# A change to a kernel

A Trainium2 kernel in Tile. Each change is traced through the code before it is run; then its result is given, and at the end why.

## The inputs

From the reference program:

~~~python
D_MODEL = 1024
BATCH = 1
SEQ = 256
DEPTH = 1
CHUNK = 64
Q_BLOCK = 128
SB_HEADS = 8
SB_HEAD_DIM = 64
SB_WIDTH = SB_HEADS * SB_HEAD_DIM
RW_HEADS = 8
RW_HEAD_DIM = 64
RW_WIDTH = RW_HEADS * RW_HEAD_DIM
W_LORA = 64
A_LORA = 64
G_LORA = 128
GN_EPS = RW_HEAD_DIM * 1e-5
N_BRANCH = 2
SB_COLS = 3 * SB_WIDTH
RW_COLS = 3 * RW_WIDTH + W_LORA + A_LORA + G_LORA
GATE_COLS = N_BRANCH * D_MODEL
IN_COLS = SB_COLS + RW_COLS + GATE_COLS
D_FF = ((8 * D_MODEL + 3 * 256 - 1) // (3 * 256)) * 256
RMS_EPS = 1e-6
MEM_LEN = 256
ATT_WIDTH = D_MODEL // 2
HEAD_DIM = 64
N_ATT_HEADS = ATT_WIDTH // HEAD_DIM
CONV_WIDTH = D_MODEL - ATT_WIDTH
CONV_K = 3
DILATED_PATTERNS = ((128, 1), (512, 4), (2048, 16))
N_MEM_HEADS = 4
MEM_HEAD_DIM = D_MODEL // N_MEM_HEADS
D_FF_2 = 4 * D_MODEL
NORM_EPS = 1e-6
NEG_INF = -1e30
IN_COLS_2 = 3 * ATT_WIDTH + 3 * CONV_WIDTH
_drawn_inputs = setup_inputs
def setup_inputs(seed=0):
    out = dict(first_inputs(seed))
    for name, value in second_inputs(seed + 1).items():
        if name != "x":
            out[name + "_2"] = value
    return out
def setup_inputs(seed=0):
    import zlib
    import numpy as np
    out = dict(_drawn_inputs(seed))
    spreads = {}
    factors = {'lnx_b': 4.558,
     'g_mix_2': 6.088,
     'g_attn_out_2': 8.0,
     'g_conv_out_2': 8.0,
     'g_xattn_2': 8.0,
     'g_mem_2': 8.0,
     'g_mlp_2': 7.439,
     'g_final_2': 2.725}
    for name, (base, spread) in spreads.items():
        noise = np.random.default_rng([zlib.crc32(name.encode()), seed]).standard_normal(out[name].shape)
        drawn = base * np.exp(spread * noise) if base else spread * noise
        out[name] = __import__('jax').numpy.asarray(drawn.astype(out[name].dtype))
    for name, factor in factors.items():
        out[name] = (out[name] * factor).astype(out[name].dtype)
    return out
~~~

## The kernel

This version passes the check below. Parts that the changes do not touch are left out, as marked.

~~~python
import math
from contextlib import ExitStack
import concourse.bass as bass
import concourse.tile as tile
from concourse import mybir
from concourse._compat import with_exitstack
F32 = mybir.dt.float32
F32R = mybir.dt.float32r
BF16 = mybir.dt.bfloat16
AF = mybir.ActivationFunctionType
ALU = mybir.AluOpType
AX = mybir.AxisListType
PSUM = bass.MemoryType.PSUM
DRAM = bass.MemoryType.DRAM
P = 128
T = 256
D = 1024
KC = D // P
KS = 4
FFN_FIRST = [("w_ffn_gate", 0), ("w_ffn_up", 0), ("w_ffn_gate", 1), ("w_ffn_up", 1)]
SW = KS * 256
AHEAD = 3
HD = 64
NH = 8
NP = NH // 2
CH = 64
FF = 2816
NEG = -1e30
EPS = 1e-6
PHASE = 192
GN_EPS = HD * 1e-5
VECS = [
# ... lines 33 to 37 left out
VOFF = {}
# ... lines 39 to 42 left out
NVEC = _o
CONSTS = [
# ... lines 45 to 48 left out
COFF = {}
# ... lines 50 to 53 left out
NCST = _o
NRES = COFF["eyeT"][0]
WEIGHTS = {
# ... lines 57 to 61 left out
}
def slabs(rows, cols, width=256):
    out, off, per = [], 0, SW // width
    for c in range(0, cols, width):
        for k in range(0, rows // P, per):
            m = min(per, rows // P - k)
            out.append((off, k, m, c))
            off += P * m * width
    return out
def width(name):
    return 256 if len(WEIGHTS[name]) < 3 else WEIGHTS[name][2]
def blocks(name):
    return -(-(WEIGHTS[name][0] // P) // (SW // width(name)))
class Net:
    def __init__(self, ctx, tc, io):
# ... lines 77 to 82 left out
        pool = lambda name, bufs=1, **k: ctx.enter_context(tc.tile_pool(name=name, bufs=bufs, **k))
        self.keep = pool("keep")
        self.cst = self.keep.tile([P, NRES], F32, name="cst")
        self.vec = self.keep.tile([P, NVEC], F32, name="vec")
        self.small = self.keep.tile([P, 8], F32, name="small")
        self.ones = self.keep.tile([P, P], F32, name="ones")
        self.pr = pool("wraw", 3)
        self.ph = pool("whi", 4)
        self.pl = pool("wlo", 4)
        acts = pool("acts")
        self.shift(acts, PHASE)
        self.xh = acts.tile([P, KC, T], F32R, name="xh")
        self.xl = acts.tile([P, KC, T], F32R, name="xl")
        self.zh = acts.tile([P, NP, T], F32R, name="zh")
        self.zl = acts.tile([P, NP, T], F32R, name="zl")
    def shift(self, pool, bytes_):
        t = pool.tile([P, bytes_ // 4], F32, name="shift")
        self.nc.gpsimd.memset(t[:, 0:1], 0.0)
    def psum(self, ctx, **bufs):
        for k, b in bufs.items():
            p = ctx.enter_context(self.tc.tile_pool(name=f"{k}{b}", bufs=b, space=PSUM, reuse_waits="tile"))
            setattr(self, "p" + k, p)
    def c(self, name):
        o, n = COFF[name]
        return self.cst[:, o:o + n]
    def load_c(self, pool, name):
        o, w = COFF[name]
        t = pool.tile([P, w], F32, name=name)
        self.nc.scalar.dma_start(t, self.io["cst"][:, o:o + w])
        return t
    def v(self, name, i):
        o = VOFF[name] + i
        return self.vec[:, o:o + 1]
    def _chain(self, ins):
        if self.last_table is not None:
            self.tc.add_manual_dep(
                ins.ins, self.last_table.name,
                mybir.DependencyInfo(mybir.DependencyClass.NoSync, mybir.DependencyReason.DATA),
                reason="table order")
        self.last_table = ins.ins
    def table(self, name):
        self._chain(self.nc.scalar.preload_act_table_set(name))
    def act(self, out, in_, func, **k):
        self._chain(self.nc.scalar.activation(out, in_, func, **k))
    def weave(self, steps):
        self.side = iter(steps)
    def unweave(self):
        for _ in self.side:
            pass
        self.side = None
    def plan(self, *items):
        for name, groups in items:
            self.queue += [(name, g * blocks(name) + b) for g in groups for b in range(blocks(name))]
    def plan_together(self, *groups, then=()):
        for b in range(blocks(groups[0][0])):
            if b == 1:
                self.plan(*then)
            self.queue += [(name, g * blocks(name) + b) for name, g in groups]
    def fetch(self, ahead):
        while self.queue and len(self.ready) < ahead:
            name, i = self.queue.pop(0)
            self.ready.append((name, i, self.slab(name, i)))
    def slab(self, name, i):
# ... lines 146 to 148 left out
        raw = self.pr.tile([P, SW], F32, tag="wraw", name="wraw")
        hi = self.ph.tile([P, SW], F32R, tag="whi", name="whi")
        lo = self.pl.tile([P, SW], F32R, tag="wlo", name="wlo")
        nc.sync.dma_start(raw[:, :w], self.io[name][off:off + P * w].rearrange("(p n) -> p n", p=P))
        nc.scalar.copy(hi[:, :w], raw[:, :w])
        nc.vector.tensor_sub(lo[:, :w], raw[:, :w], hi[:, :w].bitcast(F32))
# ... lines 155 to 157 left out
    def group(self, name, g, xh, xl, tok=False, ps=None):
        ps = self.bank() if ps is None else ps
        for b in range(blocks(name)):
            self.block(ps, name, g, b, xh, xl, tok)
        return ps
    def together(self, groups, xh, xl, between=None):
        banks = [self.bank() for _ in groups]
        for b in range(blocks(groups[0][0])):
            if b == 1 and between is not None:
                between()
            for ps, (name, g) in zip(banks, groups):
                self.block(ps, name, g, b, xh, xl, False)
        return banks
    def tokens(self, name, g, xh, xl):
        banks = [self.bank().rearrange("p c t -> p (c t)") for _ in range(2)]
        per, count = blocks(name), WEIGHTS[name][0] // P
        for b in range(per):
            hi, lo, k0, m = self.next_slab(name, g * per + b)
            for t, ps in enumerate(banks):
                tt = slice(t * P, (t + 1) * P)
                for k in range(m):
                    kk = k0 + k
# ... lines 180 to 183 left out
    def next_slab(self, name, i):
        if self.side is not None:
            next(self.side, None)
        self.fetch(AHEAD)
        which, j, slab = self.ready.pop(0)
        assert (which, j) == (name, i), (which, j, name, i)
        return slab
    def bank(self):
        return self.pmm.tile([P, 2, T], F32, tag="mm", name="mm")
    def block(self, ps, name, g, b, xh, xl, tok):
# ... lines 194 to 198 left out
        for c in range(cols):
            cc = slice(c * P, (c + 1) * P)
            for k in range(m):
                for t, (w, a) in enumerate(((hi, xh), (hi, xl), (lo, xh))):
# ... lines 203 to 210 left out
    def ax(self, name):
        return self.pax.tile([P, 512], F32, tag="ax", name=name)
    def sx(self, name):
        return self.psx.tile([P, 512], F32, tag="sx", name=name)
    def zz(self, name):
        return self.pzz.tile([P, 2, 512], F32, tag="zz", name=name)
    def mm(self, out, lhsT, rhs, start=True, stop=True):
        self.nc.tensor.matmul(out, lhsT, rhs, start=start, stop=stop, skip_group_check=True)
    def split(self, src, hi, lo):
        self.nc.scalar.copy(hi, src)
        self.nc.vector.tensor_sub(lo, src, hi.bitcast(F32))
    def rstd(self, pool, src, width, tag, turned=False):
        return self.rstd_sum(pool, [self.squares(pool, src)], width, tag, turned=turned)
    def sumsq(self, pool, s, acc):
        sq = pool.tile([P, 2, T], F32, tag="t2", name="sq", bufs=self.t2)
        self.nc.scalar.activation(sq, s, AF.Square)
        if acc is None:
            return sq
        a2 = pool.tile([P, 2, T], F32, tag="t2", name="sqa", bufs=self.t2)
        self.nc.vector.tensor_add(a2, acc, sq)
        return a2
    def turns(self, ps):
        for i in range(4):
            self.nc.tensor.transpose(ps[:, T + i % 2 * P:T + (i % 2 + 1) * P], self.c("ident"), self.c("ident"))
    def rstd_sum(self, pool, parts, width, tag, square=None, turned=False):
# ... lines 236 to 240 left out
        lg = pool.tile([P, T], F32, tag="t1", name="lg", bufs=1)
        r = pool.tile([P, T], F32, tag=tag, name=tag)
        self.act(lg, ps[:, :T], AF.Ln, bias=self.eps, scale=1.0 / width)
        self.act(r, lg, AF.Exp, scale=-0.5)
        if square is not None:
            self.act(square, lg, AF.Exp, scale=-1.0)
        return r
    def rstd_tok(self, pool, parts, width, square=None, out=None):
        pr = self.ax("rtok")
        for i, p in enumerate(parts):
            for t in range(2):
                self.mm(pr[:, t:t + 1], p[:, t * P:(t + 1) * P], self.ones[:, 0:1],
                        start=i == 0 and t == 0)
        rt = pool.tile([P, 2], F32, name="rt") if out is None else out
        self.act(rt, pr[:, 0:2], AF.Ln, bias=self.eps, scale=1.0 / width)
        if square is not None:
            self.act(square, rt, AF.Exp, scale=-1.0)
        self.act(rt, rt, AF.Exp, scale=-0.5)
        return rt
    def scaled(self, src, gname, hi, lo, first=0):
        for i, s in enumerate(src, first):
            for j in range(2):
                k, g = 2 * i + j, self.v(gname, 2 * i + j)
                self.nc.scalar.activation(hi[:, k, :], s[:, j, :], AF.Copy, scale=g)
                self.nc.vector.scalar_tensor_tensor(lo[:, k, :], s[:, j, :], g, hi[:, k, :].bitcast(F32),
                                                    op0=ALU.mult, op1=ALU.subtract)
    def squares(self, pool, src):
        acc = None
        for s in src:
            acc = self.sumsq(pool, s, acc)
        return self.folded(acc)
    def halves(self, pool, s):
        sq = self.sumsq(pool, s, None)
        return [sq[:, 0, :], sq[:, 1, :]]
    def folded(self, acc):
        self.nc.vector.tensor_add(acc[:, 0, :], acc[:, 0, :], acc[:, 1, :])
        return acc[:, 0, :]
    def normed(self, pool, src, r, gname, hi, lo):
        for i, s in enumerate(src):
            h = pool.tile([P, 2, T], F32, tag="t2", name="nh", bufs=self.t2)
            for j in range(2):
                self.nc.vector.scalar_tensor_tensor(
                    h[:, j, :], s[:, j, :], self.v(gname, 2 * i + j), r, op0=ALU.mult, op1=ALU.mult)
            self.split(h, hi[:, 2 * i:2 * i + 2, :], lo[:, 2 * i:2 * i + 2, :])
def staggered(count, *stages, apart=1):
    n = len(stages)
    for s in range(count + n - 1):
        for k, stage in zip(range(n - 1, -1, -1), stages):
            if 0 <= s - k < count:
                stage(s - k)
        for _ in range(apart):
            yield
def pair(t):
    return t.rearrange("p (o t) -> p o t", o=1).to_broadcast([P, 2, T])
def pairs(t):
    return [t[:, i:i + 2, :] for i in range(0, t.shape[1], 2)]
@with_exitstack
def network(ctx, tc, io, out):
# ... lines 299 to 326 left out
    tmp = ctx.enter_context(tc.tile_pool(name="tmp", bufs=1, reuse_waits="tile"))
    n.psum(ctx, mm=4, ax=4)
    res = ctx.enter_context(tc.tile_pool(name="res", bufs=1, reuse_waits="tile"))
    n.x = res.tile([P, KC, T], F32, name="x")
    nc.scalar.dma_start(n.x.rearrange("p c t -> p (c t)"), io["x"])
    with ExitStack() as mid:
        mem = mid.enter_context(tc.tile_pool(name="mem", bufs=1, reuse_waits="tile"))
        kT = [mem.tile([P, KC, T], F32R, name=f"kT{i}") for i in range(2)]
        vm = [mem.tile([P, 2, D], F32R, name=f"vm{i}") for i in range(2)]
        with tc.tile_pool(name="wide", bufs=1, reuse_waits="tile") as wide:
# ... lines 337 to 346 left out
def first(n):
    nc, tc = n.nc, n.tc
    with ExitStack() as ctx:
        tmp = ctx.enter_context(tc.tile_pool(name="tmp1", bufs=1))
# ... lines 351 to 353 left out
        one = ctx.enter_context(tc.tile_pool(name="one", bufs=1))
        n.shift(one, 608)
        s4 = ctx.enter_context(tc.tile_pool(name="s4", bufs=14))
        dr = ctx.enter_context(tc.tile_pool(name="dr", bufs=1, space=DRAM))
        n.shift(ctx.enter_context(tc.tile_pool(name="gap", bufs=1)), 640)
        def S(name, *shape):
            return s4.tile([P, *(shape or (NP, T))], F32, tag="s4", name=name)
        def B(name, *shape):
            return b4.tile([P, *(shape or (NP, T))], F32, tag="b4", name=name)
        xin = [S("x0"), S("x1")]
        for i in range(2):
            nc.sync.dma_start(xin[i].rearrange("p c t -> p (c t)"), n.io["x"][:, i * 1024:(i + 1) * 1024])
            n.fetch(1)
        nc.scalar.dma_start(n.vec, n.io["vec"])
# ... lines 368 to 370 left out
        xg = start.enter_context(tc.tile_pool(name="xg", bufs=1))
        gh = xg.tile([P, KC, T], F32R, name="gh")
        gl = xg.tile([P, KC, T], F32R, name="gl")
# ... lines 374 to 381 left out
        omu = one.tile([P, 14], F32, name="omu")
        o = VOFF["mu_rw"]
        nc.vector.tensor_scalar(omu, n.vec[:, o:o + 14], -1.0, 1.0, op0=ALU.mult, op1=ALU.add)
        oka = one.tile([P, NP], F32, name="oka")
        o = VOFF["k_a"]
        nc.vector.tensor_scalar(oka, n.vec[:, o:o + NP], -1.0, 1.0, op0=ALU.mult, op1=ALU.add)
        pad = [one.tile([P, 2, 272], F32, tag="pad", name=f"pad{i}", bufs=2) for i in range(2)]
# ... lines 389 to 393 left out
        def shifted(g, dst, d0, scale=None, swapped=False):
# ... lines 395 to 398 left out
            t = pad[g % 2]
            out = dst[:, d0:d0 + 2, :]
            y = tmp.tile([P, 2, T], F32, tag="c2", name="y", bufs=3) if swapped else out
            for c in range(2):
# ... lines 403 to 416 left out
        shifted(0, xs, 0, r)
        nc.sync.dma_start(n.cst, n.io["cst"][:, :NRES])
        nc.sync.dma_start(lora, n.io["lora"])
        nc.sync.dma_start(gup, n.io["g_up"])
        nc.sync.dma_start(w0b, n.io["w0"].rearrange("(o f) -> o f", o=1).to_broadcast([P, 512]))
        kf = S("k")
        shifted(1, kf, 0, r)
# ... lines 424 to 426 left out
        b4 = ctx.enter_context(tc.tile_pool(name="b4", bufs=8))
# ... lines 428 to 430 left out
        for h in range(2):
            ps = n.ax("wraw")
            n.mm(ps, xs[0:64, 0, h * P:(h + 1) * P], lora[0:64, :])
            wr = tmp.tile([P, 512], F32, tag="c2", name="wr", bufs=3)
# ... lines 435 to 454 left out
        EP = s4.tile([P, 4 * NP, CH + 1], F32, tag="rv", name="EP", bufs=3)
        nc.vector.memset(EP[:, :, 0:1], 1.0)
        EN = S("EN")
# ... lines 458 to 472 left out
        pend = one.tile([P, NP, 4], F32, name="pend")
# ... lines 474 to 477 left out
        for i in range(2):
            ps = n.ax("kss")
            ksq = tmp.tile([P, 2, T], F32, tag="c2", name="ksq", bufs=3)
            nc.scalar.activation(ksq, kk[:, 2 * i:2 * i + 2, :], AF.Square)
            n.mm(ps, n.c("blk"), ksq)
            cl = tmp.tile([P, 2, T], F32, tag="c2", name="cl", bufs=3)
# ... lines 484 to 487 left out
        AR = [S(f"AR{h}", NP, 2, P) for h in range(2)]
# ... lines 489 to 501 left out
        KB = [S(f"KB{h}", NP, 2, 2, CH) for h in range(2)]
        RX = [S(f"R{h}", NP, 2, P) for h in range(2)]
        BK = [S(f"BK{h}", NP, 2, P) for h in range(2)]
# ... lines 505 to 520 left out
        rT, vT = (s4.tile([P, NP, T], F32, tag="rv", name=k, bufs=3) for k in "rv")
# ... lines 522 to 533 left out
                                    n.c("ident"))
            nc.scalar.copy(Vt[:, h, :, :], ps.rearrange("p (j s) -> p j s", j=NP))
        bon = S("bon")
        for j in range(NP):
            nc.vector.scalar_tensor_tensor(bon[:, j, :], rT[:, j, :], n.v("r_k", j), k2[:, j, :],
                                           op0=ALU.mult, op1=ALU.mult)
        gb = S("gb")
        for i in range(2):
            ps = n.ax("bonus")
            n.mm(ps, n.c("blk"), bon[:, 2 * i:2 * i + 2, :])
            ps = ps.rearrange("p (c t) -> p c t", c=2)
            for c in range(2):
                nc.vector.tensor_mul(keep(gb[:, 2 * i:2 * i + 2, :], c), keep(ps, c),
                                     swap(vT[:, 2 * i:2 * i + 2, :], c))
        for j in range(NP):
            nc.vector.scalar_tensor_tensor(gb[:, j, :], gb[:, j, :], n.v("lnx_b", j), gT[:, j, :],
                                           op0=ALU.add, op1=ALU.mult)
            nc.scalar.activation(gT[:, j, :], gT[:, j, :], AF.Copy, scale=n.v("lnx_w", j))
        park = dr.tile([2, P, NP * T], F32, name="park")
        flat = lambda t: t.rearrange("p j c -> p (j c)")
        nc.sync.dma_start(park[0], flat(gT))
        nc.sync.dma_start(park[1], flat(gb))
        MG = [[S(f"MG{h}{q}", NP, 2, P) for q in range(2)] for h in range(2)]
        Y0 = S("Y0")
        scrM = dr.tile([2, NH, 4, 32, 32], F32, name="scrM")
        both = lambda c: n.c(c).rearrange("p (o x) -> p o x", o=1).to_broadcast([P, 2, 2 * P])
        for h in range(2):
            for q in range(2):
                pn = [n.ax("mgnh") for _ in range(2)]
                for i in range(2):
                    for c in range(2):
                        cc = slice(64 * c, 64 * c + 64)
                        for r_ in range(2):
                            rr = slice(64 * r_, 64 * r_ + 64)
                            o = pn[r_][:, i * T:(i + 1) * T].rearrange("p (a s) -> p a s", a=2)[:, :, cc]
                            n.mm(o, KB[h][rr, 2 * q + i, c].rearrange("p k s -> p (k s)"),
                                 AR[h][rr, 2 * q + i, :, cc], start=i == 0 and c == 0)
                nh = []
                for r_ in range(2):
                    ps = pn[r_].rearrange("p (i x) -> p i x", i=2)
                    nc.vector.tensor_mul(MG[h][q][:, r_:NP:2].rearrange("p i a s -> p i (a s)"), ps,
                                         both("wmask"))
                    nh.append(tmp.tile([P, 2, 2, P], F32, tag="c2", name="nhm", bufs=3))
                    nc.vector.tensor_mul(nh[r_].rearrange("p i a s -> p i (a s)"), ps, both("kmask"))
                for b in range(4):
                    bb = slice(32 * b, 32 * b + 32)
                    nc.sync.dma_start(scrM[h, 4 * q:4 * q + 4, b].rearrange("u i t -> i u t"),
                                      MG[h][q][bb, :, 0, bb])
                psn = [n.sx("nv") for _ in range(2)]
                halves = [(i, r_, slice(64 * r_, 64 * r_ + 64)) for i in range(2) for r_ in range(2)]
                for i, r_, rr in halves:
                    n.mm(psn[i][:, rr], nh[r_][:, i, 0, :], Vt[:, h, 2 * q + i, rr], start=r_ == 0)
                for i, r_, rr in halves:
                    n.mm(psn[i][rr, P:2 * P], Vt[:, h, 2 * q + i, rr], nh[r_][:, i, 1, :], start=False)
                for i in range(2):
                    j = 2 * q + i
                    nc.scalar.copy(RX[h][:, j, 1, :], psn[i][:, 0:P])
                    nc.scalar.copy(Y0[:, j, h * P:(h + 1) * P], psn[i][:, P:2 * P])
        qs, ks, vs_ = B("qs"), B("ks"), B("vs", 2, 512)
        for g in range(2):
            ps = n.group("w_sb", g, n.xh, n.xl)
            nc.scalar.activation(qs[:, 2 * g:2 * g + 2, :], ps, AF.Copy, scale=HD ** -0.5)
        for g in range(2):
            ps = n.group("w_sb", 2 + g, n.xh, n.xl)
            nc.scalar.copy(ks[:, 2 * g:2 * g + 2, :], ps)
        def sb_v(g):
            ps = n.group("w_sb", 4 + g, n.xh, n.xl, tok=True)
            nc.vector.tensor_copy(vs_[:, :, g * 256:(g + 1) * 256], ps)
        Q = s4.tile([P, 2, 528], F32, tag="rv", name="Q", bufs=3)
        qf = Q.rearrange("p g x -> p (g x)")
        for e in range(2):
            nc.sync.dma_start(qf[64 * e:64 * e + 64, :1024], scrM.rearrange("h u b i t -> (h u b) (i t)"))
        nc.vector.memset(qf[:, 0:1024:33], 1.0)
        diag = Q[:, :, :512].rearrange("p g (i t) -> p g i t", t=32)
        TF = one.tile([P, 2, 272], F32, tag="pad", name="TF", bufs=2)
        aux = one.tile([P, 2, 272], F32, tag="pad", name="aux", bufs=2)
        tf = TF.rearrange("p g x -> p (g x)")
        nc.gpsimd.memset(tf, 0.0)
        for e in range(2):
            for g in range(2):
                o = 272 * g + 8 * e
                nc.gpsimd.memset(tf[64 * e:64 * e + 64, o:o + 33 * 7 + 1:33], 1.0)
        tri = TF[:, :, :256].rearrange("p g (r t) -> p g r t", t=32)
        for t in range(1, 16):
            pr = tmp.tile([P, 2, 8, 16], F32, tag="c2", name="pr", bufs=3)
            q = diag[:, :, 0:t + 1, t:t + 1].rearrange("p g i o -> p g o i").to_broadcast([P, 2, 8, t + 1])
            nc.vector.tensor_mul(pr[:, :, :, :t + 1], tri[:, :, :, :t + 1], q)
            nc.vector.tensor_reduce(tri[:, :, :, t:t + 1], pr[:, :, :, :t + 1], axis=AX.X, op=ALU.add)
        scrX = dr.tile([64, 2, 128], F32, name="scrX")
        own, wq = (aux[:, g, :128].rearrange("p (r t) -> p r t", t=16) for g in range(2))
        nc.scalar.copy(own, tri[:, 1, :, :16])
        low16 = S("low16", 16, 16)
        for e in range(2):
            nc.sync.dma_start(scrX[:, e, :], own[64 * e:64 * e + 64].rearrange("p r t -> p (r t)"))
        for e in range(2):
            nc.sync.dma_start(low16[64 * e:64 * e + 64].rearrange("p i t -> p (i t)"),
                              scrX.rearrange("x e y -> x (e y)"))
        full = tf[:, :512].rearrange("p (g r t) -> p g r t", g=2, t=32)
        square = qf[:, :512].rearrange("p (i t) -> p i t", t=32)[:, :, 16:]
        def rows(dst, left, right):
            for r in (0, 4):
                pr = S("prw", 4, 16, 16)
                nc.vector.tensor_mul(
                    pr, left[:, r:r + 4, :].rearrange("p r (o i) -> p r o i", o=1).to_broadcast([P, 4, 16, 16]),
                    right.rearrange("p (o i) t -> p o t i", o=1).to_broadcast([P, 4, 16, 16]))
                nc.vector.tensor_reduce(dst[:, r:r + 4, :].rearrange("p r (t o) -> p r t o", o=1), pr,
                                        axis=AX.X, op=ALU.add)
        rows(wq, full[:, 0, :, :16], square)
        rows(full[:, 0, :, 16:], wq, low16)
        scrT = dr.tile([2, NH, 4, 32, 32], F32, name="scrT")
        sT = scrT.rearrange("h u b (g e r) t -> e (h u b) g (r t)", g=2, e=2)
        for e in range(2):
            nc.sync.dma_start(sT[e], tf[64 * e:64 * e + 64, :512].rearrange("p (g x) -> p g x", g=2))
        TT = [S(f"TT{h}", NH, P) for h in range(2)]
        low = n.c("low32").rearrange("p (o c) -> p o c", o=1).to_broadcast([P, NP, P])
        for h in range(2):
            nc.gpsimd.memset(TT[h], 0.0)
            for b in range(4):
                bb = slice(32 * b, 32 * b + 32)
                nc.sync.dma_start(TT[h][bb, :, bb], scrT[h, :, b, :, :].rearrange("u i t -> i u t"))
            for q in range(2):
                nc.vector.tensor_mul(MG[h][q][:, :, 0, :], MG[h][q][:, :, 0, :], low)
        sbf = tmp.tile([P, 384], F32, tag="t30", name="sbf", bufs=4)
        o, w = COFF["sbmask"]
        nc.scalar.dma_start(sbf, n.io["cst"][:, o:o + w])
        sbm = one.tile([P, 384], BF16, name="sbm")
        nc.scalar.copy(sbm, sbf)
        idb = one.tile([P, P], BF16, name="idb")
        nc.scalar.copy(idb, n.c("ident"))
        sh = b4.tile([P, NP, T], F32R, tag="b4", name="sh")
        sl = b4.tile([P, NP, T], F32R, tag="b4", name="sl")
        pz, zm = {}, {}
        half = [slice(64 * r_, 64 * r_ + 64) for r_ in range(2)]
        def sb_scores(j):
            p = pz[j] = n.zz("pz")
            for o, kc, qc in ((slice(0, T), slice(0, P), slice(0, T)), (slice(T, T + P), slice(P, T), slice(P, T))):
                for r_, rr in enumerate(half):
                    n.mm(p[:, r_, o], ks[rr, j, kc], qs[rr, j, qc], start=kc.start == 0)
            for r_ in range(2):
                n.mm(p[:, r_, :384], idb, sbm, start=False)
            z = tmp.tile([P, 2, 384], F32, tag="t30", name="zm", bufs=4)
            ab = tmp.tile([P, 2, 384], F32, tag="t30", name="ab", bufs=4)
            nc.scalar.activation(ab, p[:, :, :384], AF.Abs)
            n.act(ab, ab, AF.Exp, scale=-1.0)
            n.act(ab, ab, AF.Ln, bias=n.one)
            nc.vector.scalar_tensor_tensor(z, p[:, :, :384], 0.0, ab, op0=ALU.max, op1=ALU.add)
            zm[j] = z, ab
        def sb_weights(j):
            p, (z, ab) = pz[j], zm[j]
            for r_ in range(2):
                n.mm(p[:, r_, :384], n.c("suffix"), z[:, r_, :], start=False)
            for r_ in range(2):
                n.mm(p[:, r_, P:T], n.c("negones"), z[:, r_, T:384], start=False)
            n.act(ab, p[:, :, :384], AF.Exp)
        def sb_values(j):
            wt = zm[j][1]
            po = n.sx("po")
            for t, o, wc in ((0, slice(0, T), slice(0, T)), (1, slice(P, T), slice(T, 384))):
                for r_, rr in enumerate(half):
                    i = 2 * j + r_
                    n.mm(po[rr, o], vs_[:, t, 64 * i:64 * i + 64], wt[:, r_, wc], start=t == 0)
            of = tmp.tile([P, T], F32, tag="c2", name="of", bufs=3)
            nc.vector.tensor_copy(of, po[:, :T])
            n.split(of, sh[:, j, :], sl[:, j, :])
        early.close()
        n.psum(sb, zz=2, sx=2)
        n.weave(staggered(NP, sb_values, sb_weights, sb_scores, apart=2))
        sb_v(0)
        sb_v(1)
        gr = [B(f"gate{i}") for i in range(4)]
        def gate(g, final):
            i, h = g // 2, 2 * (g % 2)
            ps = n.group("w_gate", g, n.xh, n.xl)
            if final:
                sig(g, ps)
            else:
                nc.scalar.copy(gr[i][:, h:h + 2, :], ps)
        def sig(g, src=None):
            i, h = g // 2, 2 * (g % 2)
            for c in range(2):
                o = gr[i][:, h + c, :]
                n.act(o, o if src is None else src[:, c, :], AF.Sigmoid, bias=n.v("b_gate", 2 * g + c))
        for g in range(4):
            gate(g, False)
        n.unweave()
        sb.close()
        n.psum(late, ax=6)
        n.table("sigmoid_and_others")
        for g in range(4):
            sig(g)
        SA = [s4.tile([P, 2, NP, P], F32, tag="rv", name=f"SA{i}", bufs=3) for i in range(3)]
        Sd = [SA[i][:, 0] for i in range(3)]
        Ac = [SA[i][:, 1] for i in range(2)]
        for i in range(3):
            nc.gpsimd.memset(SA[i][:, :2 if i < 2 else 1], 0.0)
        def solve(h):
            X, px, xs, ys = RX[h], {}, {}, {}
            for q in range(2):
                px[q] = n.ax("px")
                for i in range(4):
                    u = 4 * q + i
                    n.mm(px[q][:, i * P:(i + 1) * P].rearrange("p (a s) -> p a s", a=2),
                         TT[h][:, u, :], X[:, u // 2, :, 64 * (u % 2):64 * (u % 2) + 64],
                         start=i == 0)
                xs[q] = tmp.tile([P, 4, P], F32, tag="c2", name="x0", bufs=3)
                (nc.vector.tensor_copy if q else nc.scalar.copy)(
                    xs[q].rearrange("p i s -> p (i s)"), px[q])
            yield
            for q in range(2):
                py = n.ax("py")
                for i in range(4):
                    n.mm(py[:, i * P:(i + 1) * P], MG[h][q][:, i, 0, :], xs[q][:, i, :], start=i == 0)
                ys[q] = tmp.tile([P, 4, P], F32, tag="t30", name="y1", bufs=4)
                (nc.vector.tensor_copy if q else nc.scalar.copy)(
                    ys[q].rearrange("p i s -> p (i s)"), py)
            yield
            for q in range(2):
                for i in range(4):
                    n.mm(px[q][:, i * P:(i + 1) * P], TT[h][:, 4 * q + i, :], ys[q][:, i, :], start=False)
                src = px[q].rearrange("p (j r a s) -> p j r a s", j=2, r=2, a=2)
                for i in range(2):
                    for r_ in range(2):
                        (nc.scalar.copy if r_ else nc.vector.tensor_copy)(
                            X[:, 2 * q + i, :, 64 * r_:64 * r_ + 64], src[:, i, r_])
            yield
            pg = n.ax("pg")
            py = n.ax("pgu")
            for j in range(NP):
                for a, ps in enumerate((pg, py)):
                    for r_, rr in enumerate(half):
                        n.mm(ps[rr, j * P:(j + 1) * P], X[:, j, a, rr],
                             MG[h][j // 2][:, 2 * (j % 2) + r_, 1, :], start=j == 0)
            hh = slice(h * P, (h + 1) * P)
            nc.vector.tensor_sub(AR[h][:, :, 1, :], AR[h][:, :, 1, :],
                                 pg.rearrange("p (j s) -> p j s", j=NP))
            nc.vector.tensor_add(Y0[:, :, hh], py.rearrange("p (j s) -> p j s", j=NP), Y0[:, :, hh])
        e64 = n.c("eye64").rearrange("p (o s) -> p o s", o=1).to_broadcast([P, NP, CH])
        def state(c, prev):
            h, cc = c // 2, slice(CH * (c % 2), CH * (c % 2) + CH)
            oc = slice(CH - CH * (c % 2), P - CH * (c % 2))
            X = RX[h]
            pb, pk = n.ax("pb"), n.ax("pk")
            if prev is not None:
                pa = n.ax("pa")
            for j in range(NP):
                jj = slice(j * P, (j + 1) * P)
                n.mm(pk[:, jj], BK[h][oc, j, 1, :], Vt[oc, h, j, :], start=j == 0)
                n.mm(pb[:, jj], BK[h][cc, j, 0, :], X[cc, j, 1, :], start=j == 0)
                if prev is not None:
                    n.mm(pa[:, jj], X[cc, j, 0, :], BK[h][cc, j, 0, :], start=j == 0)
            if prev is not None:
                for r_, rr in enumerate(half):
                    nc.vector.tensor_sub(
                        Ac[c - 1][rr, :, rr], e64[rr],
                        pa[rr, :].rearrange("p (j s) -> p j s", j=NP)[:, :, rr])
                for j in range(NP):
                    n.mm(pb[:, j * P:(j + 1) * P], Ac[c - 1][:, j, :], prev[:, j, :], start=False)
            for r_, rr in enumerate(half):
                part = lambda p: p[rr, :].rearrange("p (j s) -> p j s", j=NP)[:, :, rr]
                nc.scalar.copy(Sd[c][rr, :, rr], part(pk))
                nc.vector.tensor_add(Sd[c][rr, :, rr], Sd[c][rr, :, rr], part(pb))
                nc.vector.tensor_mul(Sd[c][rr, :, rr], Sd[c][rr, :, rr],
                                     pend[rr, :, c:c + 1].to_broadcast([64, NP, CH]))
        def outputs(h):
            cs = [c for c in (2 * h, 2 * h + 1) if c > 0]
            ps = n.ax("ys")
            w = len(cs) * CH
            tt = slice(cs[0] * CH, (h + 1) * P)
            for j in range(NP):
                for i, c in enumerate(cs):
                    n.mm(ps[:, j * w + i * CH:j * w + (i + 1) * CH], Sd[c - 1][:, j, :],
                         AR[h][:, j, 1, (c % 2) * CH:(c % 2 + 1) * CH], start=j == 0 and i == 0)
            nc.vector.tensor_add(Y0[:, :, tt], ps[:, :NP * w].rearrange("p (j s) -> p j s", j=NP),
                                 Y0[:, :, tt])
        def recurrence():
            s0, s1 = solve(0), solve(1)
            next(s0)
            yield
            next(s0)
            yield
            next(s0)
            next(s1)
            yield
            next(s0, None)
# ... lines 818 to 834 left out
        def normalized():
            n.table("natural_log_exp_and_others")
            yc, gw, gb = S("yc"), S("gw"), S("gb")
            nc.sync.dma_start(flat(gw), park[0])
            nc.sync.dma_start(flat(gb), park[1])
            oh, ol = norm["o"] = [s4.tile([P, NP, T], F32R, tag="s4", name=k) for k in ("oh", "ol")]
            pv = {}
            for i in range(2):
                ii = slice(2 * i, 2 * i + 2)
                ps = n.ax("mean")
                n.mm(ps, n.c("blk"), Y0[:, ii, :])
# ... lines 846 to 848 left out
                sq = tmp.tile([P, 2, T], F32, tag="c2", name="ysq", bufs=3)
# ... lines 850 to 852 left out
            for i in range(2):
                ii = slice(2 * i, 2 * i + 2)
                yi = yc[:, ii, :]
                ps = n.ax("var")
                n.mm(ps, n.c("blk"), pv[i])
                lv = tmp.tile([P, 2, T], F32, tag="t30", name="lgv", bufs=4)
# ... lines 859 to 862 left out
                nc.vector.tensor_add(yi, yi, gb[:, ii, :])
                n.split(yi, oh[:, ii, :], ol[:, ii, :])
            yield
        n.weave(recurrence())
        for g in range(4, 8):
            gate(g, True)
        for g in range(4):
            ps = n.group("w_sb_out", g, sh, sl)
            o = gr[g // 2][:, 2 * (g % 2):2 * (g % 2) + 2, :]
            nc.vector.tensor_mul(o, ps, o)
# ... lines 873 to 876 left out
        for g in range(4):
            ps = n.group("w_rw_out", g, oh, ol)
            gg = slice(2 * (g % 2), 2 * (g % 2) + 2)
            t = tmp.tile([P, 2, T], F32, tag="t2", name="mt", bufs=n.t2)
            nc.vector.tensor_mul(t, ps, gr[2 + g // 2][:, gg, :])
            nc.vector.tensor_add(t, t, gr[g // 2][:, gg, :])
            hi, lo = (n.zh, n.zl) if g < 2 else (n.xh, n.xl)
            n.split(t, hi[:, 2 * g:2 * g + 2, :], lo[:, 2 * g:2 * g + 2, :])
def branch_add(n, tmp, pool, w, hi, lo, gname, filler, after, side=False):
    nc = n.nc
    f = pool.tile([P, KC, T], F32, tag="f", name="f")
# ... lines 888 to 898 left out
    filler()
    for i, (a, b) in enumerate(zip(pairs(f), pairs(n.x))):
        nc.vector.tensor_mul(a, a, r)
        nc.vector.tensor_add(b, b, a)
        n.scaled([b], after, n.xh, n.xl, i)
def plain_add(n, w, hi, lo, between=None):
    for g, ps in enumerate(n.together([(w, g) for g in range(4)], hi, lo, between)):
        n.nc.vector.tensor_add(n.x[:, 2 * g:2 * g + 2, :], ps, n.x[:, 2 * g:2 * g + 2, :])
def ffn(n, tmp, wide, filler):
    nc, tc = n.nc, n.tc
    with tc.tile_pool(name="ffn", bufs=1, reuse_waits="tile") as pool:
# ... lines 910 to 914 left out
        fh = pool.tile([P, FF // P, T], F32R, name="fh")
        fl = pool.tile([P, FF // P, T], F32R, name="fl")
        for g in range(FF // 256):
            pg = banks[2 * g] if g < 2 else n.group("w_ffn_gate", g, n.xh, n.xl)
            s = tmp.tile([P, 2, T], F32, tag="t2", name="s", bufs=n.t2)
# ... lines 920 to 922 left out
            m = tmp.tile([P, 2, T], F32, tag="t2", name="m", bufs=n.t2)
            nc.vector.tensor_mul(m, pu, r)
            nc.vector.tensor_mul(m, m, s)
            n.split(m, fh[:, 2 * g:2 * g + 2, :], fl[:, 2 * g:2 * g + 2, :])
        n.table("natural_log_exp_and_others")
        branch_add(n, tmp, wide, "w_ffn_down", fh, fl, "norm_ffn_post", filler, "g_mix_2")
def memory(n, mem, wide, tmp, kT, vm):
    nc = n.nc
    m = wide.tile([P, KC, T], F32, tag="f", name="mraw")
    nc.scalar.dma_start(m.rearrange("p c t -> p (c t)"), n.io["mem"])
    mh = mem.tile([P, KC, T], F32R, name="memh")
    ml = mem.tile([P, KC, T], F32R, name="meml")
# ... lines 935 to 938 left out
    def kv(g, ps=None):
        ps = n.group("w_kv_mem_2", g, mh, ml, tok=g >= 4, ps=ps)
        if g < 4:
            k = tmp.tile([P, 2, T], F32, tag="t2", name="k", bufs=n.t2)
            nc.vector.tensor_mul(k, ps, r)
            n.split(k, kT[0][:, 2 * g:2 * g + 2, :], kT[1][:, 2 * g:2 * g + 2, :])
        else:
            cc = slice((g - 4) * 256, (g - 3) * 256)
            for t in range(2):
                nc.scalar.activation(vm[0][:, t, cc], ps[:, t, :], AF.Copy, scale=rt[:, t:t + 1])
                nc.vector.scalar_tensor_tensor(vm[1][:, t, cc], ps[:, t, :], rt[:, t:t + 1],
                                               vm[0][:, t, cc].bitcast(F32), op0=ALU.mult, op1=ALU.subtract)
    return kv
def hybrid(n, tmp, kv):
    nc, tc = n.nc, n.tc
    with ExitStack() as ctx:
        pool = ctx.enter_context(tc.tile_pool(name="hyb", bufs=1, reuse_waits="tile"))
        yh = pool.tile([P, KC, T], F32R, name="yh")
        yl = pool.tile([P, KC, T], F32R, name="yl")
        r2 = pool.tile([P, T], F32, name="r2")
        rs = []
        def norms():
            acc = n.squares(tmp, pairs(n.x))
            rs.append(pair(n.rstd_sum(pool, [acc], D, "rm", r2)))
            rs.append(n.rstd_tok(pool, [acc], D))
        banks = n.together([("w_in_2", g) for g in range(4)], n.xh, n.xl, norms)
        r, rt = rs
        q = pool.tile([P, NP, T], F32, name="q2")
        k = pool.tile([P, NP, T], F32, name="k2")
        v = pool.tile([P, 2, 512], F32, name="v2")
# ... lines 969 to 973 left out
        at = pool.tile([P, NP, T], F32, name="at")
        dil = n.load_c(pool, "dil").rearrange("p (h s) -> p h s", h=2)
        ws, wts = {}, {}
        half = [slice(64 * r_, 64 * r_ + 64) for r_ in range(2)]
        def scores(j):
            pz = [n.ax("pz") for _ in range(2)]
            for o, qc, kc in ((slice(0, P), slice(0, P), slice(0, P)), (slice(P, P + T), slice(P, T), slice(0, T))):
                for r_, rr in enumerate(half):
                    n.mm(pz[r_][:, o], q[rr, j, qc], k[rr, j, kc], start=o.start == 0)
            w = ws[j] = pool.tile([P, 2, 384], F32, tag="t30", name="w", bufs=3)
            st = pool.tile([P, 2, 8], F32, tag="st2", name="st2", bufs=2)
            parts = [(r_, h, slice(P * h, P + T * h)) for r_ in range(2) for h in range(2)]
            for r_, h, cols in parts:
                wc, sc = w[:, r_, cols], st[:, r_, :]
# ... lines 988 to 994 left out
        def turned(j):
            wt = wts[j] = pool.tile([P, 2, 384], F32, tag="t30", name="wt2", bufs=3)
            for r_ in range(2):
                pt = n.ax("pt")
                for b in range(3):
                    nc.tensor.transpose(pt[:, b * P:(b + 1) * P], ws[j][:, r_, b * P:(b + 1) * P], n.c("ident"))
                nc.scalar.copy(wt[:, r_, :], pt[:, :384])
        def values(j):
            wt = wts[j]
            po = n.bank().rearrange("p c t -> p (c t)")
            for t, o, wc in ((0, slice(0, T), slice(0, T)), (1, slice(P, T), slice(T, 384))):
                for r_, rr in enumerate(half):
                    i = 2 * j + r_
                    n.mm(po[rr, o], v[:, t, 64 * i:64 * i + 64], wt[:, r_, wc], start=t == 0)
            nc.vector.tensor_copy(at[:, j, :], po[:, :T])
        def dilated():
            yield from staggered(NP, values, turned, scores, apart=2)
            ra = n.rstd(tmp, pairs(at), 512, "ra", turned=True)
            n.normed(tmp, pairs(at), ra, "g_attn_out_2", yh, yl)
            yield
# ... lines 1015 to 1020 left out
        bg = pool.tile([P, NP, T], F32, name="bg")
        cg = pool.tile([P, NP, T], F32, name="cg")
        u = pool.tile([P, NP, T + 2], F32, name="u")
        cv = pool.tile([P, NP, T], F32, name="cv")
# ... lines 1025 to 1031 left out
        for g in range(2):
            gg = slice(2 * g, 2 * g + 2)
            ps = n.group("w_in_2", 10 + g, n.xh, n.xl)
            nc.vector.tensor_mul(u[:, gg, 2:], ps, cg[:, gg, :])
# ... lines 1036 to 1043 left out
        def conv_norm():
            rc = n.rstd(tmp, pairs(cv), 512, "rs", turned=True)
            kv(4, n.ax("kv").rearrange("p (c t) -> p c t", c=2))
            n.normed(tmp, pairs(cv), rc, "g_conv_out_2", yh[:, NP:, :], yl[:, NP:, :])
        plain_add(n, "w_out_2", yh, yl, conv_norm)
def cross(n, tmp, kT, vm, kv):
    nc, tc = n.nc, n.tc
    with ExitStack() as ctx:
        pool = ctx.enter_context(tc.tile_pool(name="xat", bufs=1, reuse_waits="tile"))
        oh = pool.tile([P, KC, T], F32R, name="xoh")
        ol = pool.tile([P, KC, T], F32R, name="xol")
# ... lines 1055 to 1059 left out
        rn = pool.tile([P, 2], F32, name="rn")
        nc.vector.tensor_scalar(rn, rt, -1.0, None, op0=ALU.mult)
        qh, ql, ws, wts = {}, {}, {}, {}
        for h in range(4):
            qh[h] = pool.tile([P, 2, T], F32R, tag="qh", name="qh", bufs=4)
            ql[h] = pool.tile([P, 2, T], F32R, tag="ql", name="ql", bufs=4)
# ... lines 1066 to 1068 left out
        def three(o, terms):
            m = [(a, b) for ah, al, bh, bl in terms for a, b in ((ah, bh), (ah, bl), (al, bh))]
            return [(o, a, b) for a, b in m]
        def scores(h):
            pz = n.ax("pz")
            for t in range(2):
                tt = slice(t * P, (t + 1) * P)
                for i, (o, a, b) in enumerate(three(pz[:, t * T:(t + 1) * T], [
                        (qh[h][:, c, tt], ql[h][:, c, tt], kT[0][:, 2 * h + c, :], kT[1][:, 2 * h + c, :])
                        for c in range(2)])):
                    n.mm(o, a, b, start=t == 0 and i == 0)
            st = pool.tile([P, 8], F32, tag="st", name="st", bufs=4)
            w = ws[h] = tmp.tile([P, 2, T], F32, tag="t2", name="w", bufs=n.t2)
# ... lines 1082 to 1092 left out
        def turned(h):
            pt = n.ax("pt")
            for s in range(2):
                for t in range(2):
                    nc.tensor.transpose(pt[:, s * T + t * P:s * T + (t + 1) * P],
                                        ws[h][:, t, s * P:(s + 1) * P], n.c("ident"))
            wts[h] = [pool.tile([P, 2, T], F32R, tag=f"xw{i}", name=f"xw{i}", bufs=2) for i in range(2)]
            pt = pt.rearrange("p (s t) -> p s t", s=2)
            nc.scalar.copy(wts[h][0], pt)
            nc.vector.tensor_sub(wts[h][1], pt, wts[h][0].bitcast(F32))
        def values(h):
            po = n.ax("po")
            for c in range(2):
                cc = slice(h * 256 + c * P, h * 256 + (c + 1) * P)
                for i, (o, a, b) in enumerate(three(po[:, c * T:(c + 1) * T], [
                        (vm[0][:, s, cc], vm[1][:, s, cc], wts[h][0][:, s, :], wts[h][1][:, s, :])
                        for s in range(2)])):
                    n.mm(o, a, b, start=c == 0 and i == 0)
            po = po.rearrange("p (c t) -> p c t", c=2)
            hh = slice(2 * h, 2 * h + 2)
            nc.scalar.copy(oh[:, hh, :], po)
            nc.vector.tensor_sub(ol[:, hh, :], po, oh[:, hh, :].bitcast(F32))
        def attention():
            for steps in ([(scores, 0)], [(turned, 0), (scores, 1)], [(values, 0), (turned, 1), (scores, 2)],
                          [(values, 1), (turned, 2), (scores, 3)], [], [(values, 2), (turned, 3)], [],
                          [(values, 3)]):
                for f, h in steps:
                    f(h)
                yield
# ... lines 1122 to 1126 left out
def mlp(n, tmp, out):
    nc, tc = n.nc, n.tc
    with ExitStack() as ctx:
        pool = ctx.enter_context(tc.tile_pool(name="mlp", bufs=1, reuse_waits="tile"))
        n.shift(pool, 512)
        ah = pool.tile([P, 32, T], F32R, name="ah")
        al = pool.tile([P, 32, T], F32R, name="al")
        n.scaled(pairs(n.x), "g_mlp_2", n.xh, n.xl)
        gf = pool.tile([P, D], F32, name="gf")
        r2 = pool.tile([P, 2], F32, name="r2")
        xt = pool.tile([P, 2, D], F32, name="xt")
        def norm():
            n.rstd_tok(pool, [n.squares(tmp, pairs(n.x))], D, square=r2)
        def turned():
            for f in range(2):
                pt = n.ax("turn")
                for i in range(4):
                    nc.tensor.transpose(pt[:, i * P:(i + 1) * P],
                                        n.v("g_final_2", 4 * f + i).to_broadcast([P, P]), n.c("ident"))
                nc.scalar.copy(gf[:, f * 512:(f + 1) * 512], pt)
                yield
# ... lines 1148 to 1157 left out
        for g in range(16):
            ps = banks[g] if g < 4 else n.group("w_up_2", g, n.xh, n.xl)
            a = tmp.tile([P, 2, T], F32, tag="t2", name="a", bufs=n.t2)
            nc.scalar.activation(a, ps, AF.Relu)
            m = tmp.tile([P, 2, T], F32, tag="t2", name="m", bufs=n.t2)
            nc.vector.scalar_tensor_tensor(m, ps, 0.0, a, op0=ALU.max, op1=ALU.mult)
            n.split(m, ah[:, 2 * g:2 * g + 2, :], al[:, 2 * g:2 * g + 2, :])
        n.unweave()
        o = pool.tile([P, 2, D], F32, name="o")
        st = pool.tile([P, 2, 4], F32, name="fst")
        for g in range(2):
            gg = slice(g * 512, (g + 1) * 512)
            for t, ps in enumerate(n.tokens("w_down_2", g, ah, al)):
                y = xt[:, t, gg]
                nc.vector.scalar_tensor_tensor(y, ps, r2[:, t:t + 1], y, op0=ALU.mult, op1=ALU.add)
                sq = tmp.tile([P, 512], F32, tag="t2", name="sq", bufs=n.t2)
                nc.scalar.activation(sq, y, AF.Square, accum_out=st[:, t, g:g + 1])
                nc.vector.tensor_mul(o[:, t, gg], y, gf[:, gg])
        for t in range(2):
# ... lines 1177 to 1180 left out
            for f in range(2):
# ... lines 1182 to 1184 left out
                else:
                    nc.scalar.activation(oo, oo, AF.Copy, scale=s[:, 3:4])
                nc.sync.dma_start(out[t * P:(t + 1) * P, f * 512:(f + 1) * 512], oo)
def constants():
    import numpy as np
# ... lines 1190 to 1193 left out
    same = i[:, None] // 64 == i[None, :] // 64
# ... lines 1195 to 1199 left out
    c["suffix"] = np.where(i[:, None] >= i[None, :], f(-1), f(0))
    c["negones"] = np.full((P, P), -1, f)
    tri = np.where(i[:, None] < i[None, :], f(0), f(NEG))
    c["sbmask"] = np.concatenate([tri, np.zeros((P, P), f), tri], 1)
# ... lines 1204 to 1209 left out
    c["eye64"] = np.tile(np.eye(64, dtype=f), (2, 1))
# ... lines 1211 to 1216 left out
def arrays_of(inputs):
# ... lines 1218 to 1223 left out
    mu = g["mu_rw"].reshape(-1)
    lo = slice(1536, 1792)
    order = lambda t: np.concatenate([t[..., lo], t[..., 512:1024], t[..., 0:512], t[..., 1024:1536]], -1)
    vecs = dict(g)
# ... lines 1228 to 1243 left out
        for _, k0, r, c0 in slabs(*WEIGHTS[k]):
# ... lines 1245 to 1248 left out
def kernel(**inputs):
# ... lines 1250 to 1254 left out
    for name, a in arrays_of(inputs).items():
        arrays[f"in_{name}"] = a
        io[name] = nc.dram_tensor(f"in_{name}", a.shape, mybir.dt.from_np(a.dtype), kind="ExternalInput").ap()
    out = nc.dram_tensor("out_0", (T, D), F32, kind="ExternalOutput").ap()
# ... lines 1259 to 1263 left out
~~~

## The check

Each version is built for the chip and then run in the instruction-level simulator with its race detector on. The run must end, and the outputs must be finite and agree with the reference within bounds. A version can fail by a data race, a semaphore race, a deadlock, NaN or inf, wrong values, a read of memory that it has not written, or a refusal by the build. The simulator fills memory that was never written with NaN and refuses most reads of bytes that still belong to an earlier tile. Tile gives a tile its slot at its first write; tiles of one tag take their slots in the order in which the code first writes them, while other ready work may be reordered; a deadlock over slots is found when the kernel is built.

## Change 1, to the kernel above

~~~diff
--- before.py
+++ after.py
@@ -630,29 +630,31 @@
                               scrX.rearrange("x e y -> x (e y)"))
         full = tf[:, :512].rearrange("p (g r t) -> p g r t", g=2, t=32)
         square = qf[:, :512].rearrange("p (i t) -> p i t", t=32)[:, :, 16:]
-        def rows(dst, left, right):
-            for r in (0, 4):
-                pr = S("prw", 4, 16, 16)
+        def rows(dst, left, right, prods):
+            for r, pr in zip((0, 4), prods):
                 nc.vector.tensor_mul(
                     pr, left[:, r:r + 4, :].rearrange("p r (o i) -> p r o i", o=1).to_broadcast([P, 4, 16, 16]),
                     right.rearrange("p (o i) t -> p o t i", o=1).to_broadcast([P, 4, 16, 16]))
                 nc.vector.tensor_reduce(dst[:, r:r + 4, :].rearrange("p r (t o) -> p r t o", o=1), pr,
                                         axis=AX.X, op=ALU.add)
-        rows(wq, full[:, 0, :, :16], square)
-        rows(full[:, 0, :, 16:], wq, low16)
+        prods = [S("prw", 4, 16, 16) for _ in range(4)]
+        rows(wq, full[:, 0, :, :16], square, prods[:2])
         scrT = dr.tile([2, NH, 4, 32, 32], F32, name="scrT")
         sT = scrT.rearrange("h u b (g e r) t -> e (h u b) g (r t)", g=2, e=2)
-        for e in range(2):
-            nc.sync.dma_start(sT[e], tf[64 * e:64 * e + 64, :512].rearrange("p (g x) -> p g x", g=2))
         TT = [S(f"TT{h}", NH, P) for h in range(2)]
         low = n.c("low32").rearrange("p (o c) -> p o c", o=1).to_broadcast([P, NP, P])
         for h in range(2):
             nc.gpsimd.memset(TT[h], 0.0)
-            for b in range(4):
-                bb = slice(32 * b, 32 * b + 32)
-                nc.sync.dma_start(TT[h][bb, :, bb], scrT[h, :, b, :, :].rearrange("u i t -> i u t"))
             for q in range(2):
                 nc.vector.tensor_mul(MG[h][q][:, :, 0, :], MG[h][q][:, :, 0, :], low)
+        def inverted():
+            rows(full[:, 0, :, 16:], wq, low16, prods[2:])
+            for e in range(2):
+                nc.sync.dma_start(sT[e], tf[64 * e:64 * e + 64, :512].rearrange("p (g x) -> p g x", g=2))
+            for h in range(2):
+                for b in range(4):
+                    bb = slice(32 * b, 32 * b + 32)
+                    nc.sync.dma_start(TT[h][bb, :, bb], scrT[h, :, b, :, :].rearrange("u i t -> i u t"))
         sbf = tmp.tile([P, 384], F32, tag="t30", name="sbf", bufs=4)
         o, w = COFF["sbmask"]
         nc.scalar.dma_start(sbf, n.io["cst"][:, o:o + w])
@@ -715,6 +717,8 @@
                 n.act(o, o if src is None else src[:, c, :], AF.Sigmoid, bias=n.v("b_gate", 2 * g + c))
         for g in range(4):
             gate(g, False)
+            if g == 1:
+                inverted()
         n.unweave()
         sb.close()
         n.psum(late, ax=6)
~~~

### Trace

1. The hunks in order.
 - `rows` takes a new argument `prods` and no longer calls `S("prw", 4, 16, 16)` itself. It touches tag `s4` (pool `s4`, `bufs=14`).
 - `prods = [S("prw", 4, 16, 16) for _ in range(4)]` makes four tiles of tag `s4`. The first `rows` uses numbers 0 and 1.
 - The second `rows`, the two `scrT` stores and the eight `TT` block loads move into `inverted()`. The `TT` memsets and the `low` masking of `MG` stay where they were.
 - `inverted()` is called in the gate loop after `gate(1, False)`, ahead of `gate(2, False)`. Shapes, PSUM tags and DRAM tiles are unchanged, and no semaphore is written by hand.

2. The operands of the first `rows`. `left = full[:, 0, :, :16]`, `right = square`, `dst = wq`. Trip r=0 writes `prods[0]` (4·16·16 = 1024 floats, 4096 bytes) and reduces it into `wq[:, 0:4]`; trip r=4 does the same with `prods[1]` and `wq[:, 4:8]`. `zip((0, 4), prods)` with `prods[:2]` gives two trips. The second call gets `prods[2:]`, also two trips: r=0 with `prods[2]`, r=4 with `prods[3]`. Indices and names agree, and each product is written by `tensor_mul` before its `tensor_reduce` reads it. This closes at those lines.

3. Does the late `inverted()` read the right data? `low16` is filled from `scrX`, `wq` is a view of `aux`, and `full` is a view of `TF`. `TF` and `aux` have tag `pad`, `bufs=2`, in pool `one`. The printed code between the first `rows` and the call writes no other `pad` tile: `sbm` and `idb` are separate tiles of `one`. So `wq` and `full` keep their contents. `tf[...]` is stored to `scrT` after the reduce into `full[:, 0, :, 16:]`, in code order, and the `TT` loads read `scrT` after that. Tile tracks these dependencies, so no order is missing. The zeroed background of `TT[h]` is written by `nc.gpsimd.memset(TT[h], 0.0)` before the loads, also in code order. No data fault here.

4. Does the tile creation order matter for slots? `prods` is created before `TT`, but a slot is given at the first write. First writes of tag `s4` in the new code run: `low16` (DMA), `prods[0]`, `prods[1]`, `TT0` (memset), `TT1` (memset), and only then `prods[2]` and `prods[3]` inside `inverted()`. Before the change the order was `low16`, four `prw`, `TT0`, `TT1`. So two products now come behind both `TT` tiles.

5. Which `s4` tiles are held when `prods[2]` wants its slot? The later readers, one by one:
 - `AR0`, `AR1`: `solve` updates `AR[h][:, :, 1, :]` and `outputs` reads it. 2.
 - `RX0`, `RX1`: `solve` has `X = RX[h]`, `state` reads `X[cc, j, 1, :]`. Running total 4.
 - `BK0`, `BK1`: `state` reads `BK[h][oc, j, 1, :]` and `BK[h][cc, j, 0, :]`. Total 6.
 - `MG[h][q]`, four tiles: `solve` reads `MG[h][q][:, i, 0, :]` and plane 1. Total 10.
 - `Y0`: `solve`, `outputs` and `normalized` read it. Total 11.
 - `low16`: `rows(full[:, 0, :, 16:], wq, low16, prods[2:])` reads it. Total 12.
 - `TT0`, `TT1`: memset already, then loaded and read in `solve`. Total 14.
 All of these come from `S(...)`, tag `s4`, with 14 slots. `Q`, `EP`, `rT`, `vT` and `SA` use tag `rv` with `bufs=3` and do not count. Where `Vt` is allocated is left out; if it were in `s4` the total would be larger still. `KB` is last read in the `MG` loop and `gT`, `gb` are last read by the `park` stores, so those three can go.

6. Can the first 14 be obtained at all? With 11 long-lived tiles and `low16`, two slots remain for `prods[0]` and `prods[1]`; both are released after their reductions. `TT0` and `TT1` then take those two. That is 14 of 14, so the memsets can go ahead, and `prods[2]` finds no free slot. (With one further resident, `TT1` would already wait.)

7. Could any of the 14 be released before `prods[2]` is written? A release depends on all accessors of the tile.
 - `low16`: its last readers are the two `tensor_mul` instructions that write `prods[2]` and `prods[3]`. It cannot leave before `prods[2]` has its slot.
 - `TT0`, `TT1`: their last readers are the matmuls in `solve`, after the loads from `scrT`, which follow the store of `tf`, which follows the reduce of `prods[2]` and `prods[3]`.
 - `RX`, `MG`, `AR`, `Y0`: last accessed in or after `solve(h)`, whose first matmul reads `TT[h][:, u, :]`; same chain.
 - `BK`: `pk` matmuls need only `BK` and `Vt`, but `n.mm(pb[:, jj], BK[h][cc, j, 0, :], X[cc, j, 1, :], ...)` needs the solved `X`. Same chain.
 So each holder waits for something downstream of `prods[2]`, and `prods[2]` waits for a holder. The cycle is closed.

8. Could reordering save it, by giving `prods[2]` a slot before `TT1`? Tiles of one tag are first written in code order, and the `TT` memsets precede the `inverted()` call. The scheduler may hoist other ready work, but not swap these two first writes. In the earlier version the same peak was 12 plus at most two `prw`, all of which finished, together with `low16`, before `TT0` and `TT1` needed slots, so 13 known tiles stayed afterwards.

9. Remaining places, briefly. `inverted()` between `gate(1)` and `gate(2)` uses VectorE and the sync queue; it opens no PSUM tile, so the `mm`, `zz` and `sx` banks are unaffected. The woven `sb_*` steps use tags `t30` and `c2` of `tmp` and `b4` tiles, none of which is `s4`. VectorE operands stay in SBUF with the same views as before. The DMA into `TT[h][bb, :, bb]` has its partitions in dim 0. No second fault appears.

10. Weighing. The only fault found is the demand for a fifteenth `s4` slot by `prods[2]`, while `low16`, `TT0`, `TT1` and eleven recurrence tiles fill the fourteen. It does not depend on the schedule, and every accessor that could free a slot is behind the blocked instruction. Space per partition does not grow, so a refusal for size is not expected. The forecast is a slot deadlock, found when the kernel is built.

Verdict before the run: it deadlocks (chance of passing: 4 in 100).

### Result

The version deadlocked.

~~~text
DeadlockException: Deadlock detected!
Tile TT1_1326 (needed by I-1330, InstMemset from kernel.py::647) is waiting for a slot of tag 's4' of pool 's4' (bufs=14); all of that tag's slots are held by AR0_486, AR1_487, BK0_504, BK1_505, MG00_860, MG01_861, MG10_862, MG11_863, R0_502, R1_503, TT0_1325, Vt_822, Y0_864, low16_1311.
Tile whi_2580 (needed by I-2583, InstTensorCopy from kernel.py::153) is waiting for a slot of tag 'whi' (without tag= or offset=, a tile's tag is its name) of pool 'whi' (bufs=4); all of that tag's slots are held by whi_2437, whi_2469, whi_2508, whi_2544.
Tile wraw_2764 (needed by I-2767, InstDMACopy from kernel.py::152) is waiting for a slot of tag 'wraw' (without tag= or offset=, a tile's tag is its name) of pool 'wraw' (bufs=3); all of that tag's slots are held by wraw_2579, wraw_2615, wraw_2734.
If the tiles on a line above must be live at the same time, raise bufs= for their tag or give some of them another tag.
  line 1263, in kernel: with tile.TileContext(nc) as tc:
~~~

## Trying a fix

Steps 4 to 8 found this fault; step 6's parenthesis fits the message. `Vt_822` is the further resident, so `TT1_1326` already waits at I-1330 while `TT0_1325` and `low16_1311` hold two of the 14 slots, and `prods[2]` and `prods[3]` queue behind it.

~~~diff
--- before.py
+++ after.py
@@ -645,5 +645,4 @@
         low = n.c("low32").rearrange("p (o c) -> p o c", o=1).to_broadcast([P, NP, P])
         for h in range(2):
-            nc.gpsimd.memset(TT[h], 0.0)
             for q in range(2):
                 nc.vector.tensor_mul(MG[h][q][:, :, 0, :], MG[h][q][:, :, 0, :], low)
@@ -653,4 +652,5 @@
                 nc.sync.dma_start(sT[e], tf[64 * e:64 * e + 64, :512].rearrange("p (g x) -> p g x", g=2))
             for h in range(2):
+                nc.gpsimd.memset(TT[h], 0.0)
                 for b in range(4):
                     bb = slice(32 * b, 32 * b + 32)
~~~

Twelve recurrence tiles and `low16` hold 13 slots. The four products pass one after another through the fourteenth; then `low16` and `prods[3]` release, and `TT0` and `TT1` fill 14, the first-write order of the passing kernel. The second product, store and loads stay deferred. No bytes are added, and each memset still precedes its block loads. The remaining risk is a second fault around the late call, which the build refusal may have hidden; it looks small. Chance of passing: 92 in 100.

The patched version passed the check.

The run confirms the forecast: the patched version builds and passes, though it was not run on a chip. The patch cures the slot cycle and adds no ordering elsewhere. It gives up the place of the `TT` memsets ahead of the first gates in the code; the second `rows`, the stores and the block loads keep the later place that the change gave them. No second fault showed behind the first. The printed code shows no other place to mend.

## Why change 1 failed

The case turns on the stated rule that tiles of one tag are first written in code order. When a tile waits on a full tag, at least one holder must be able to reach its last use without the waiting tile or anything queued behind it. The passing kernel kept both `rows` calls ahead of the `TT` memsets, so `low16` had been read for the last time before either `TT` tile asked for a slot.

On a chip. The build stops while the instructions are being ordered, so no program exists and nothing reaches a chip.

The trace in hindsight. Steps 4 and 7 decided it: the late `prods[2]` and `prods[3]` follow `TT1`, and `low16` cannot leave before them.

Step 5 left open where `Vt` is allocated (left-out lines); the message lists it as a holder, so its "Total 14" is 15. Step 6, "two slots remain": with `low16` 13 are held, so one remains. Also "the memsets can go ahead": that of `TT1` cannot. Step 8, "12 plus at most two `prw`": 13 plus one, since two products can share the last slot in turn; and "13 known tiles" left out `Vt`, 14 in all. Step 7 counts `TT1` among the 14 holders, but `TT1` holds no slot, and `prods[2]` is queued behind it. Step 10, "a fifteenth `s4` slot by `prods[2]`": `TT1` asks for it, and the fourteen are filled by twelve recurrence tiles, `low16` and `TT0`.

To carry over. When a change moves the last reader of a tile later, past first writes of other tiles of the same tag, list that tag's live tiles against `bufs`, and check whether that reader, or anything it waits for, needs a slot queued behind the blocked one.
